# A change to a kernel

A Trainium2 kernel in raw Bass. Each change is traced through the code before it is run; then its result is given, and at the end why.

## The inputs

From the reference program:

~~~python
D_MODEL = 1024
BATCH = 1
SEQ = 1024
DEPTH = 2
D_CONV = 512
CONV_WIDTH = 31
N_HEADS = 8
D_HEAD_OUT = 64
D_ATTN = N_HEADS * D_HEAD_OUT
D_MIX = D_CONV + D_ATTN
Q_LORA = 256
KV_LORA = 128
N_IDX_HEADS = 8
D_IDX = 64
TOPK_MAX = 256
N_BUCKETS = 32
MAX_DISTANCE = 128
Q_BLOCK = 128
EPS = 1e-6
SPLIT_SIZES = (D_CONV, D_CONV, D_CONV, Q_LORA, KV_LORA, D_IDX, N_IDX_HEADS, D_ATTN)
D_IN_PROJ = sum(SPLIT_SIZES)
DEPTH_2 = 1
D_RG = D_MODEL
RG_BLOCK_W = 256
RG_BLOCKS = D_RG // RG_BLOCK_W
CONV_W = 4
RG_C = 8.0
HG_EXPAND = 128
HG_HEADS = D_MODEL // HG_EXPAND
HG_DK = HG_EXPAND
HG_DV = D_MODEL // HG_HEADS
HG_CHUNK = 32
F_MIN = 1e-30
D_FF = 4 * D_MODEL
NORM_EPS = 1e-6
SPLIT_SIZES_2 = (D_RG, D_RG, HG_HEADS * HG_DK, HG_HEADS * HG_DK, HG_HEADS * HG_DV, HG_HEADS * HG_DV, D_MODEL, D_MODEL)
D_IN = sum(SPLIT_SIZES_2)
SPLIT_POINTS = tuple(np.cumsum(SPLIT_SIZES_2)[:-1].tolist())
_drawn_inputs = setup_inputs
def setup_inputs(seed=0):
    out = dict(first_inputs(seed))
    for name, value in second_inputs(seed + 1).items():
        if name != "x":
            out[name + "_2"] = value
    return out
def setup_inputs(seed=0):
    import zlib
    import numpy as np
    out = dict(_drawn_inputs(seed))
    spreads = {}
    factors = {'conv_b': 2.841,
     'conv_ln_b': 3.891,
     'q_norm_g': 3.692,
     'norm_mix_2': 3.859,
     'b_r_2': 55.567,
     'b_i_2': 28.669,
     'hg_norm_2': 23.253,
     'norm_mlp_2': 12.406,
     'norm_final_2': 7.409,
     'conv_b_2': 5.228}
    for name, (base, spread) in spreads.items():
        noise = np.random.default_rng([zlib.crc32(name.encode()), seed]).standard_normal(out[name].shape)
        drawn = base * np.exp(spread * noise) if base else spread * noise
        out[name] = __import__('jax').numpy.asarray(drawn.astype(out[name].dtype))
    for name, factor in factors.items():
        out[name] = (out[name] * factor).astype(out[name].dtype)
    return out
~~~

## The kernel

This version passes the check below. Parts that the changes do not touch are left out, as marked.

~~~python
from contextlib import ExitStack
import concourse.bass as bass
import concourse.mybir as mybir
import numpy as np
F32, BF16, I32 = mybir.dt.float32, mybir.dt.bfloat16, mybir.dt.int32
ALU, ACT, AX = mybir.AluOpType, mybir.ActivationFunctionType, mybir.AxisListType
P = 128
T = 1024
NT = T // P
D = 1024
KT = D // P
LAYERS = 2
NH = 8
TAPS, TAPS_2 = 31, 4
TOPK = 256
EPS = 1e-6
NEG = -3.0e38
# ... lines 18 to 24 stand in the diff
CHUNKS += [(2, f"{c}{b}") for b in range(4) for c in B_CHUNKS]
CHUNKS += [(2, f"o{j}") for j in range(4)]
MLP = [("up", 0)] + [c for j in range(1, 16) for c in (("up", j), ("dn", j - 1))] + [("dn", 15)]
CHUNKS += [(2, f"{c}{j}") for c, j in MLP]
CHUNK_AT = {c: n for n, c in enumerate(CHUNKS)}
VEC = {}
_at = 0
for _name, _n in [("c", 8), ("g_pre", 16), ("conv_w", 2 * 4 * TAPS), ("conv_b", 8), ("ln_g", 8), ("ln_b", 8),
# ... lines 33 to 41 left out
    big = 16 + (np.log(nf / np.float32(16)) / np.float32(np.log(8.0)) * np.float32(16)).astype(np.int32)
# ... lines 43 to 58 left out
def build(nc, ap, events):
    ctx = ExitStack()
    with ctx:
# ... lines 62 to 71 left out
        s_conv_act = ctx.enter_context(nc.semaphore("conv_act"))
        s_conv_dve = ctx.enter_context(nc.semaphore("conv_dve"))
# ... lines 74 to 78 left out
        s_g_out = [ctx.enter_context(nc.semaphore(f"g_out{i}")) for i in range(4)]
        s_gemm = ctx.enter_context(nc.semaphore("gemm"))
        s_gp_in = ctx.enter_context(nc.semaphore("gp_in"))
# ... lines 82 to 100 left out
        s_qt_hi = ctx.enter_context(nc.semaphore("qt_hi"))
        s_qt_lo = ctx.enter_context(nc.semaphore("qt_lo"))
        s_r2 = ctx.enter_context(nc.semaphore("r2"))
        s_read_act = ctx.enter_context(nc.semaphore("read_act"))
# ... lines 105 to 108 left out
        s_rms = ctx.enter_context(nc.semaphore("rms"))
        s_rs_hi = ctx.enter_context(nc.semaphore("rs_hi"))
        s_rs_lo = ctx.enter_context(nc.semaphore("rs_lo"))
# ... lines 112 to 117 stand in the diff
        s_w_in = [ctx.enter_context(nc.semaphore(f"w_in{i}")) for i in range(RING)]
        s_w_split = ctx.enter_context(nc.semaphore("w_split"))
        s_weigh = ctx.enter_context(nc.semaphore("weigh"))
# ... lines 121 to 132 left out
        readers = (s_act_setup, s_conv_act, s_conv_dve, s_dve_setup, s_dve_step, s_gemm, s_hf, s_hgrn_act, s_hgrn_dve, s_latent_act, s_latent_dve, s_lmax, s_ot_lo, s_pt_lo, s_qt_lo, s_read_act, s_relu, s_weigh, s_x_sum, s_x_y, s_y_half, s_y_tok, s_ya)
# ... lines 134 to 136 left out
        def mark(sem, *what, by=1):
            counts[sem.name] = counts.get(sem.name, 0) + by
            assert (sem.name, *what) not in seen, (sem.name, what)
            seen[(sem.name, *what)] = counts[sem.name]
            return by
        def also(sem, *what):
            seen[(sem.name, *what)] = counts[sem.name]
        def when(sem, *what):
            return events[(sem.name, *what)] if events else 1
        con = sb("con", [P, NCON])
        ident, ones, reverse = con[:, 0:128], con[:, 128:256], con[:, 256:384]
# ... lines 148 to 174 left out
        big = [psum("big0", [P, 1024]), psum("big1", [P, 1024])]
# ... lines 176 to 181 left out
        def take(pe, pool, *what):
            n = turns.get(pool, 0) % len(pools[pool])
            turns[pool] = turns.get(pool, 0) + 1
            before = last_use.get((pool, n))
            if before and events:
                sem, value = events[("read", *before)]
                pe.wait_ge(sems[sem], value)
            last_use[(pool, n)] = what
            slot[what] = n
            return pools[pool][n]
        def freed(sem, *what):
            seen[("read", *what)] = (sem.name, counts[sem.name])
        def tile(pool, *what):
            return pools[pool][slot[what]]
# ... lines 196 to 203 left out
        def v_(name, i, n=1):
            return vec[:, VEC[name] + i:VEC[name] + i + n]
        hT = (ht_hi, ht_lo)
        AP_ = ap
        DIAG = [diag[:, 0, :], diag[:, 1, :]]
        TP = T + TAPS - 1
        X_TOK = fl(0, 8192).rearrange("p (t d) -> p t d", t=NT)
        A_CONV = fl(0, 4 * TP).rearrange("p (c t) -> p c t", c=4)
        ACC = fl(4 * TP, 4096).rearrange("p (c t) -> p c t", c=4)
# ... lines 213 to 233 left out
        RBC = fl(at, 1024)
# ... lines 235 to 249 left out
        HFW = fl(at - 256 - 1024, 1024)
        A_CONV_SQ = fl(0, 4096).rearrange("p (c t) -> p c t", c=4)
        LN_T = [bf(4 * TP, 4096).rearrange("p (c t) -> p c t", c=4), bf(4 * TP + 2048, 4096).rearrange("p (c t) -> p c t", c=4)]
        GB = [fl(at - 256 - 1024 - 1024 - 2048 - 4224 - 4096 + 1024 * i, 1024) for i in range(4)]
        cb = RBC.rearrange("p (k m) -> p k m", k=KT)
        GPR = HFW
        GLD = [HFW, RBC]
        def mask_of(tb):
            return causal[:, P:2 * P] if tb == 0 else causal[:, :] if tb == 1 else score[tb]
        def s_(at, n=1):
            return small[:, at:at + n]
        S_SSQ, S_RSTD, S_SSQ2, S_RSTD2, S_GS, S_W, S_NMX, S_SUM, S_RIN = 0, 8, 16, 24, 32, 96, 160, 162, 164
        S_CNT, S_KEEP, S_T, S_C, S_EPS = 168, 176, 184, 240, 248
# ... lines 263 to 286 left out
        FO = [fl(23552, 1024), fl(24576, 1024)]
        JNK = fl(25600, 1024)
        SP8, NSP8, LB, OLB = [SCOL[:, 8 * i:8 * i + 8] for i in range(4)]
# ... lines 290 to 297 stand in the diff
            sp.dma_start(AP_["xs"][l][i * P:(i + 1) * P, :], PB[i % 2]).then_inc(s_x_out[i % 2], mark(s_x_out[i % 2], l, i, by=16))
        @block.sync
        def _(sp):
            def ada(i):
                l, n, k = ADA_PIECES[i]
                if i >= 8:
                    sp.wait_ge(s_ada_used, when(s_ada_used, i - 8))
                sp.dma_start(ADA[:, i % 8, :], AP_["w_ada"][l, k * P:(k + 1) * P, n * 512:(n + 1) * 512]).then_inc(s_ada_in[i % 8], mark(s_ada_in[i % 8], i, by=16))
            def weights(n):
                if n >= RING:
                    sp.wait_ge(s_w_split, when(s_w_split, n - RING))
                sp.dma_start(stage[:, n % RING, :], AP_["w"][n]).then_inc(s_w_in[n % RING], mark(s_w_in[n % RING], n, by=16))
            sp.dma_start(vec[:, :], AP_["vec"]).then_inc(s_vec_in, mark(s_vec_in, by=16))
            for i in range(8):
                ada(i)
            sp.dma_start(hot[:, :], AP_["hot"]).then_inc(s_hot_in, mark(s_hot_in, by=16))
            sp.dma_start(relb[:, :], AP_["rel_bias"]).then_inc(s_relb_in, mark(s_relb_in, by=16))
            for i in range(NT):
                sp.dma_start(X_TOK[:, i, :], AP_["x"][i * P:(i + 1) * P, :]).then_inc(s_x_in[i], mark(s_x_in[i], 0, i, by=16))
                for j in range(3):
                    ada(8 + 3 * i + j)
                if i == 1:
                    sp.dma_start(con[:, :], AP_["con"]).then_inc(s_con_in, mark(s_con_in, by=16))
                if i == 2:
                    sp.wait_ge(s_act_setup, when(s_act_setup, "bias_row"))
                    sp.dma_start(AP_["rb"], bias_row).then_inc(s_rb_out, mark(s_rb_out, by=16))
                if i == 4:
                    sp.wait_ge(s_rb_out, when(s_rb_out))
                    sp.dma_start(TOEP, bass.AP(AP_["rb"].tensor, 0, [[1, P], [384, NH], [1, 2 * P]])).then_inc(s_toep_in, mark(s_toep_in, by=16))
            for n in range(RING):
                weights(n)
            for l in range(LAYERS):
# ... lines 330 to 343 stand in the diff
                for l in range(LAYERS):
                    if n == (l + 1) * len(L_CHUNKS) + 2:
                        for i in range(NT):
# ... lines 347 to 349 left out
                            else:
                                sp.wait_ge(s_weigh, when(s_weigh, "uv", l, NT - 1, NH - 1))
                                sp.wait_ge(s_turn, when(s_turn, "all", l, NT - 1, NH - 1))
                            src = AP_["x"] if l == 0 else AP_["xs"][l - 1]
                            sp.dma_start(PB[i % 2], src[i * P:(i + 1) * P, :]).then_inc(s_x_old[i % 2], mark(s_x_old[i % 2], l, i, by=16))
# ... lines 355 to 357 left out
                if n == CHUNK_AT[(2, "o2")]:
                    sp.wait_ge(s_hgrn_dve, when(s_hgrn_dve, "y2_f", 3, 1))
                    sp.wait_ge(s_hgrn, when(s_hgrn, "o_ss", 3, 1))
                    for i in range(NT):
                        sp.wait_ge(s_x_out[i % 2], when(s_x_out[i % 2], 1, i))
                        sp.dma_start(XR[:, i, :], AP_["xs"][1][i * P:(i + 1) * P, :]).then_inc(s_x_in[i], mark(s_x_in[i], 2, i, by=16))
# ... lines 364 to 366 left out
            sp.dma_start(NF, AP_["norm_final"].partition_broadcast(P)).then_inc(s_nf_in, mark(s_nf_in, by=16))
            for i in range(NT):
                sp.wait_ge(s_fin, when(s_fin, i))
                sp.dma_start(AP_["out"][i * P:(i + 1) * P, :], FO[i % 2]).then_inc(s_out[i % 2], mark(s_out[i % 2], i, by=16))
# ... lines 371 to 373 left out
        def _(pool):
# ... lines 375 to 377 left out
            for n in range(len(CHUNKS)):
# ... lines 379 to 384 left out
                pool.tensor_tensor(w_lo[:, n % RING, :], stage[:, n % RING, :], w_hi[:, n % RING, :], ALU.subtract).then_inc(s_w_split, mark(s_w_split, n))
        @block.tensor
        def _(pe):
# ... lines 388 to 399 left out
            def ada_cols(l):
                g = take(pe, "big", "ada", l)
                for n in range(4):
                    for k in range(KT):
                        i = ADA_AT[(l, n, k)]
                        pe.wait_ge(s_ada_in[i % 8], when(s_ada_in[i % 8], i))
                        for q in range(4):
                            ins = pe.matmul(g[:, (n * 4 + q) * 8 + k:(n * 4 + q) * 8 + k + 1],
                                            ADA[:, i % 8, q * P:(q + 1) * P], s_(S_C + k),
                                            start=True, stop=True)
                        ins.then_inc(s_ada_used, mark(s_ada_used, i))
                also(s_ada_used, "all", "ada", l)
# ... lines 412 to 433 left out
            def gates(l, c):
                pe.wait_ge(s_w_split, when(s_w_split, CHUNK_AT[(l, f"g{c}")]))
                gemm_f(l, f"g{c}", 0, ("g", l, 2 * c))
                gemm_f(l, f"g{c}", 1, ("g", l, 2 * c + 1))
                chunk_used(l, f"g{c}", s_gemm)
# ... lines 439 to 451 left out
            def ones_sum(key, srcs):
                g = take(pe, "big", *key)
                for half in range(2):
                    for j, s in enumerate(srcs):
                        ins = pe.matmul(g[:, half * 512:(half + 1) * 512], ones, s[:, half * 512:(half + 1) * 512],
                                        start=j == 0, stop=j == len(srcs) - 1)
                ins.then_inc(s_gemm, mark(s_gemm, *key))
            def out_proj(l, yT):
                for c in range(4):
                    pe.wait_ge(s_w_split, when(s_w_split, CHUNK_AT[(l, f"o{c}")]))
# ... lines 462 to 474 left out
            pe.matmul(g[0:NH, 0:384], relb[:, :], hot[:, :], start=True, stop=True).then_inc(s_turn, mark(s_turn, "bias"))
            pe.wait_ge(s_act_setup, when(s_act_setup, "c_act"))
            ada_cols(0)
            pe.wait_ge(s_con_in, when(s_con_in))
            for l in range(LAYERS):
                transpose_x(l)
                pe.wait_ge(s_ht_lo, when(s_ht_lo, "all", l))
                for ct in range(4):
                    pe.wait_ge(s_w_split, when(s_w_split, CHUNK_AT[(l, f"u{ct}")]))
                    gemm_f(l, f"u{ct}", 0, ("uv", l, ct))
                    gemm_f(l, f"u{ct}", 1, ("ug", l, ct))
                    chunk_used(l, f"u{ct}", s_gemm)
                pe.wait_ge(s_w_split, when(s_w_split, CHUNK_AT[(l, "cq")]))
                gemm_f(l, "cq", 0, ("cq", l, 0))
                gemm_f(l, "cq", 1, ("cq", l, 1))
                chunk_used(l, "cq", s_gemm)
                pe.wait_ge(s_w_split, when(s_w_split, CHUNK_AT[(l, "kvk")]))
                gemm_f(l, "kvk", 0, ("kv", l))
                gemm_f(l, "kvk", 1, ("ki", l))
                chunk_used(l, "kvk", s_gemm)
                pe.wait_ge(s_latent_act, when(s_latent_act, "cq_sq", l))
                ones_sum(("cqs", l), [SQ[:, 0:1024], SQ[:, 1024:2048]])
# ... lines 497 to 503 stand in the diff
                for tb in range(NT):
                    for k in range(KT):
# ... lines 506 to 512 stand in the diff
                    ins = pe.transpose(g[:, s * P:(s + 1) * P], RAW[:, s * P:(s + 1) * P], ident)
                ins.then_inc(s_gemm, mark(s_gemm, "kvtok", l))
                pe.wait_ge(s_latent_dve, when(s_latent_dve, "cq_lo", l, 1))
                for n in range(4):
                    g = take(pe, "big", "qi", l, n)
                    for half in range(2):
                        for k in range(2):
                            ins = mm3(pe, g[:, half * 512:(half + 1) * 512],
                                      [x[:, 0, k * 512 + n * P:k * 512 + (n + 1) * P] for x in w],
# ... lines 522 to 531 stand in the diff
                    N = (tb + 1) * P
                    for h in range(NH):
                        g = take(pe, "big", "s", l, tb, h)
                        r0 = (h % 2) * 64
                        for c0 in range(0, N, 512):
                            c1 = min(N, c0 + 512)
# ... lines 538 to 543 stand in the diff
                for n in range(4):
                    gemm_f(l, "pw2", n, ("pw2", l, n), rhs=LN_T, kts=4, cw=512)
                chunk_used(l, "pw2", s_gemm)
# ... lines 547 to 553 stand in the diff
                pe.wait_ge(s_w_split, when(s_w_split, CHUNK_AT[(l, "uq")]))
                pe.wait_ge(s_w_split, when(s_w_split, CHUNK_AT[(l, "uv")]))
                uq, uv = chunk(l, "uq", 2), chunk(l, "uv", 1)
                pe.wait_ge(s_latent_dve, when(s_latent_dve, "kvtok_lo", l))
                steps = [(tb, h) for tb in range(NT) for h in range(NH)]
                def queries(tb):
                    g = take(pe, "big", "qt", l, tb)
                    for h in range(NH):
                        for k in range(2):
                            ins = mm3(pe, g[:, h * P:(h + 1) * P], [x[:, k, h * P:(h + 1) * P] for x in uq],
                                      [x[:, k, tb * P:(tb + 1) * P] for x in CQ], k == 0, k == 1)
                    ins.then_inc(s_gemm, mark(s_gemm, "qt", l, tb))
                def logits(tb, h):
                    N = (tb + 1) * P
                    pe.wait_ge(s_qt_lo, when(s_qt_lo, l, tb))
                    g = take(pe, "big", "lg", l, tb, h)
# ... lines 570 to 731 left out
        def _(act):
# ... lines 733 to 749 left out
            for l in range(LAYERS):
# ... lines 751 to 760 left out
                for ct in range(4):
                    act.wait_ge(s_gemm, when(s_gemm, "uv", l, ct))
                    act.activation(A_CONV[:, ct, TAPS - 1:TP], tile("big", "uv", l, ct)[:, :], ACT.Copy).then_inc(s_read_act, mark(s_read_act, "uv", l, ct))
                    freed(s_read_act, "uv", l, ct)
                    act.wait_ge(s_gemm, when(s_gemm, "ug", l, ct))
                    act.activation(ACC[:, ct, :], tile("big", "ug", l, ct)[:, :], ACT.Sigmoid).then_inc(s_read_act, mark(s_read_act, "ug", l, ct))
# ... lines 767 to 769 left out
                for k in range(2):
                    act.wait_ge(s_gemm, when(s_gemm, "cq", l, k))
                    g = tile("big", "cq", l, k)
                    act.activation(CQ_RAW[:, k, :], g[:, :], ACT.Copy).then_inc(s_latent_act, mark(s_latent_act, "cq_raw", l, k))
                    act.activation(SQ[:, k * T:(k + 1) * T], g[:, :], ACT.Square).then_inc(s_latent_act, mark(s_latent_act, "cq_sq", l, k))
# ... lines 775 to 778 left out
                act.activation(RAW, tile("big", "kv", l)[:, :], ACT.Copy).then_inc(s_latent_act, mark(s_latent_act, "kv_raw", l))
                act.activation(HFW, tile("big", "kv", l)[:, :], ACT.Square).then_inc(s_latent_act, mark(s_latent_act, "kv_sq", l))
                freed(s_latent_act, "kv", l)
                act.wait_ge(s_gemm, when(s_gemm, "ki", l))
                act.activation(RB, tile("big", "ki", l)[:, :], ACT.Copy).then_inc(s_latent_act, mark(s_latent_act, "ki_raw", l))
                act.activation(KID[0], tile("big", "ki", l)[:, :], ACT.Copy).then_inc(s_latent_act, mark(s_latent_act, "ki_hi", l))
# ... lines 785 to 787 left out
                act.activation(RB, tile("big", "cqs", l)[:, :], ACT.Sqrt, scale=1.0 / 256, bias=s_(S_EPS)).then_inc(s_latent_act, mark(s_latent_act, "cq_rms", l))
                freed(s_latent_act, "cqs", l)
                act.wait_ge(s_gemm, when(s_gemm, "kvs", l))
                act.activation(SQ[:, 0:T], tile("big", "kvs", l)[:, :], ACT.Sqrt, scale=1.0 / 128, bias=s_(S_EPS)).then_inc(s_latent_act, mark(s_latent_act, "kv_rms", l))
                freed(s_latent_act, "kvs", l)
                if l == 0:
                    act.wait_ge(s_ada_used, when(s_ada_used, 31))
                else:
                    act.wait_ge(s_weigh, when(s_weigh, "uv", l - 1, NT - 1, NH - 1))
                    act.wait_ge(s_xn, when(s_xn, l, NT - 1))
                def gate(ct, buf):
                    act.wait_ge(s_gemm, when(s_gemm, "g", l, ct))
                    act.activation(buf, tile("big", "g", l, ct)[:, :], ACT.Silu).then_inc(s_read_act, mark(s_read_act, "g", l, ct))
                    freed(s_read_act, "g", l, ct)
                    act.wait_ge(s_read_act, when(s_read_act, "g", l, ct))
                    act.dma_start(AP_["gs"][ct], buf).then_inc(s_g_out[ct % 4], mark(s_g_out[ct % 4], l, ct, by=16))
                gate(0, GB[0])
                gate(1, GB[1])
                for k in range(2):
                    act.wait_ge(s_latent_dve, when(s_latent_dve, "cq_n", l, k))
# ... lines 808 to 839 stand in the diff
                    N = (tb + 1) * P
                    act.wait_ge(s_gemm, when(s_gemm, "s", l, tb, h))
                    if i >= 2:
# ... lines 843 to 854 stand in the diff
                    act.activation(ht_hi[:, n, :], GLD[n % 2], ACT.Copy).then_inc(s_conv_act, mark(s_conv_act, "yc_hi", l, n))
                    if n < 2:
                        act.wait_ge(s_conv_dve, when(s_conv_dve, "yc_lo", l, n))
                        act.dma_start(GLD[n % 2], AP_["gs"][n + 2]).then_inc(s_g_in[n % 2], mark(s_g_in[n % 2], l, n + 2, by=16))
                for c in range(2):
                    for tp in range(4):
                        act.wait_ge(s_gemm, when(s_gemm, "yc", l, c, tp))
                        act.activation(X_TOK[:, 2 * tp:2 * tp + 2, c * 512:(c + 1) * 512], tile("big", "yc", l, c, tp)[:, :].rearrange("p (j c) -> p j c", j=2),
                                       ACT.Copy).then_inc(s_y_half, mark(s_y_half, l, c, tp))
                        freed(s_y_half, "yc", l, c, tp)
                steps = [(tb, h) for tb in range(NT) for h in range(NH)]
                n = len(steps)
                act.wait_ge(s_conv_dve, when(s_conv_dve, "yc_lo", l, 3))
                def queries(tb):
# ... lines 869 to 871 left out
                    act.activation(QT[tb % 2][0], tile("big", "qt", l, tb)[:, :].rearrange("p (h t) -> p h t", h=NH), ACT.Copy,
                                   scale=float(P) ** (-0.5)).then_inc(s_qt_hi, mark(s_qt_hi, l, tb))
                queries(0)
                for i in range(n + 7):
                    if i < n and steps[i][1] == 0:
# ... lines 877 to 879 left out
                        else:
                            for ct in range(4):
                                act.wait_ge(s_g_out[ct], when(s_g_out[ct], l, ct + 4))
                        act.dma_start(GR[tb % 2], AP_["gs"][4:8, :, tb * P:(tb + 1) * P].rearrange("c p t -> p c t")).then_inc(s_gr_in[tb % 2], mark(s_gr_in[tb % 2], l, tb, by=16))
                    if 2 <= i < n + 2:
                        tb, h = steps[i - 2]
                        for q0 in range(0, tb + 1, 4):
# ... lines 887 to 890 left out
                            act.activation(PT[h % 2][0][:, q0 * P:(q0 + m) * P], tile("t", "pt", l, tb, h, q0)[:, 0:m * P], ACT.Copy).then_inc(s_pt_hi, mark(s_pt_hi, l, tb, h, q0))
                    if 4 <= i < n + 4:
                        tb, h = steps[i - 4]
                        act.wait_ge(s_weigh, when(s_weigh, "ov", l, tb, h))
                        if i >= 6:
                            act.wait_ge(s_weigh, when(s_weigh, "uv", l, *steps[i - 6]))
                        act.activation(OT[h % 2][0], tile("o", "o", l, i - 1)[:, 0:P], ACT.Copy).then_inc(s_ot_hi, mark(s_ot_hi, l, tb, h))
# ... lines 898 to 922 left out
                act.activation(out, tile("big", *key)[:, :], func, **kw).then_inc(s_read_act, mark(s_read_act, *key))
# ... lines 924 to 942 left out
                    g = tile("big", "f", b, c)
# ... lines 944 to 956 left out
                    act.activation(VT[:, 2 * tp:2 * tp + 2, :], tile("big", "v", b, tp)[:, :].rearrange("p (j c) -> p j c", j=2)[:, :, 0:256], ACT.Copy).then_inc(s_hgrn_act, mark(s_hgrn_act, "v_in", b, tp))
# ... lines 958 to 1047 left out
        def _(dve):
            steps_ = [0]
            def step(ins):
                steps_[0] += 1
                ins.then_inc(s_dve_step, 1)
                dve.wait_ge(s_dve_step, steps_[0])
# ... lines 1054 to 1058 left out
            def ada(l):
                dve.wait_ge(s_ada_used, when(s_ada_used, "all", "ada", l))
                step(dve.tensor_reduce(s_(S_T, 16), tile("big", "ada", l)[:, 0:128].rearrange("p (n k) -> p n k", k=8), AX.X, ALU.add))
                freed_by_step("ada", l)
                step(dve.tensor_tensor(GSL[l], s_(S_T, 16), v_("b_ada", l * 24, 16), ALU.add))
                dve.scalar_tensor_tensor(GSL[l][:, 8:16], GSL[l][:, 8:16], 1.0, v_("g_pre", l * 8, 8), ALU.add, ALU.mult).then_inc(s_dve_setup, mark(s_dve_setup, "gain", l))
            def freed_by_step(*what):
                seen[("read", *what)] = ("dve_step", steps_[0])
            def gate(l):
                dve.wait_ge(s_ada_used, when(s_ada_used, "all", "gate", l))
                dve.wait_ge(s_b_gate_in, when(s_b_gate_in, l))
                dve.wait_ge(s_gp_in, when(s_gp_in, l))
                step(dve.tensor_tensor(gate_row[:, l, :], gate_row[:, l, :], tile("big", "gate", l)[:, :], ALU.add))
                freed_by_step("gate", l)
                dve.tensor_tensor(gate_row[:, l, :], gate_row[:, l, :], GPR, ALU.mult).then_inc(s_dve_setup, mark(s_dve_setup, "gate_row", l))
# ... lines 1074 to 1079 left out
            def ht_part(l):
                for half in range(2):
                    for kp in range(4):
                        dve.wait_ge(s_gemm, when(s_gemm, "hx", l, half, kp))
                        g = tile("big", "hx", l, half, kp)
                        for kk in range(2):
# ... lines 1086 to 1088 left out
                            dve.tensor_scalar(HF[kk], g[:, kk * 512:(kk + 1) * 512], GSL[l][:, 8 + k:9 + k], GSL[l][:, k:k + 1], ALU.mult, ALU.add).then_inc(s_hf, mark(s_hf, l, half, k))
                        freed(s_hf, "hx", l, half, kp)
                        for kk in range(2):
                            k = 2 * kp + kk
                            dve.wait_ge(s_ht_hi, when(s_ht_hi, l, half, k))
                            dve.tensor_tensor(ht_lo[:, k, half * 512:(half + 1) * 512], HF[kk], ht_hi[:, k, half * 512:(half + 1) * 512], ALU.subtract).then_inc(s_ht_lo, mark(s_ht_lo, l, half, k))
# ... lines 1095 to 1098 left out
            for i in range(NT):
                dve.tensor_scalar(X_TOK[:, i, :], X_TOK[:, i, :], s_(S_RSTD2 + i), None, ALU.mult).then_inc(s_xn, mark(s_xn, 0, i))
            ada(0)
            for l in range(LAYERS):
                dve.wait_ge(s_dve_setup, when(s_dve_setup, "gain", l))
                ht_part(l)
                if l == 0:
                    dve.wait_ge(s_act_setup, when(s_act_setup, "toep_hi"))
                    dve.tensor_tensor(toep_lo[:, :, :], TOEP, toep_hi[:, :, :], ALU.subtract).then_inc(s_dve_setup, mark(s_dve_setup, "toep_lo"))
                dve.memset(A_CONV[:, :, 0:TAPS - 1], 0.0).then_inc(s_dve_setup, mark(s_dve_setup, "pad", l))
                dve.wait_ge(s_dve_setup, when(s_dve_setup, "pad", l))
                def latents():
                    dve.wait_ge(s_latent_act, when(s_latent_act, "ki_hi", l))
                    dve.tensor_tensor(KID[1], RB, KID[0], ALU.subtract).then_inc(s_latent_dve, mark(s_latent_dve, "ki_lo", l))
                    dve.wait_ge(s_latent_act, when(s_latent_act, "cq_rms", l))
                    step(dve.reciprocal(RB, RB))
                    for k in range(2):
                        dve.wait_ge(s_latent_act, when(s_latent_act, "cq_raw", l, k))
                        dve.scalar_tensor_tensor(CQ_RAW[:, k, :], CQ_RAW[:, k, :], v_("qg", l * 2 + k), RB, ALU.mult, ALU.mult).then_inc(s_latent_dve, mark(s_latent_dve, "cq_n", l, k))
                    dve.wait_ge(s_latent_act, when(s_latent_act, "kv_rms", l))
                    step(dve.reciprocal(SQ[:, 0:T], SQ[:, 0:T]))
                    dve.scalar_tensor_tensor(RAW, RAW, v_("kvg", l), SQ[:, 0:T], ALU.mult, ALU.mult).then_inc(s_latent_dve, mark(s_latent_dve, "kv_n", l))
                    for k in range(2):
                        dve.wait_ge(s_latent_act, when(s_latent_act, "cq_hi", l, k))
# ... lines 1123 to 1131 stand in the diff
                    step(dve.tensor_scalar(ACC[:, ct, :], A_CONV[:, ct, 0:T], v_("conv_w", w0), v_("conv_b", l * 4 + ct), ALU.mult, ALU.add))
                    for k in range(1, TAPS):
                        ins = dve.scalar_tensor_tensor(ACC[:, ct, :], A_CONV[:, ct, k:k + T], v_("conv_w", w0 + k), ACC[:, ct, :], ALU.mult, ALU.add)
# ... lines 1135 to 1140 stand in the diff
                dve.wait_ge(s_latent_act, when(s_latent_act, "kvtok_hi", l))
                dve.tensor_tensor(KVK[1], tile("big", "kvtok", l)[:, :].rearrange("p (s c) -> p s c", s=NT), KVK[0], ALU.subtract).then_inc(s_latent_dve, mark(s_latent_dve, "kvtok_lo", l))
# ... lines 1143 to 1165 stand in the diff
                for i, (tb, h) in enumerate(steps):
                    N = (tb + 1) * P
                    w = s_(S_W + tb * 8 + h)
                    dve.wait_ge(s_relu, when(s_relu, l, i))
                    if h == 0:
# ... lines 1171 to 1175 left out
                        step(dve.tensor_tensor(score[tb][:, N - P:N], score[tb][:, N - P:N], causal[:, P:2 * P], ALU.add))
                    else:
                        dve.wait_ge(s_acc, when(s_acc, l, i - 1))
                        dve.scalar_tensor_tensor(score[tb], PB[i % 2][:, 0:N], w, score[tb], ALU.mult, ALU.add).then_inc(s_acc, mark(s_acc, l, i))
# ... lines 1180 to 1182 left out
                cnt = s_(S_CNT, nb)
                def count(thr, op=ALU.is_ge):
                    for j, tb in enumerate(TBS):
# ... lines 1186 to 1191 stand in the diff
                        dve.wait_ge(s_g_in[n % 2], when(s_g_in[n % 2], l, n))
                        dve.wait_ge(s_turn, when(s_turn, "wi", l))
                        dve.tensor_tensor(GLD[n % 2], tile("big", "pw2", l, n)[:, :], GLD[n % 2], ALU.mult).then_inc(s_conv_dve, mark(s_conv_dve, "yc", l, n))
                        freed(s_conv_dve, "pw2", l, n)
                        dve.wait_ge(s_conv_act, when(s_conv_act, "yc_hi", l, n))
                        dve.tensor_tensor(ht_lo[:, n, :], GLD[n % 2], ht_hi[:, n, :], ALU.subtract).then_inc(s_conv_dve, mark(s_conv_dve, "yc_lo", l, n))
                    dve.wait_ge(s_conv_dve, when(s_conv_dve, "yc_lo", l, 3))
                    if l == 0:
                        dve.tensor_copy(cb, s_(S_C, 8).unsqueeze(2).broadcast_to((P, 8, P))).then_inc(s_dve_setup, mark(s_dve_setup, "cb"))
                count(lambda j: 0.0)
                step(dve.tensor_scalar(hit, cnt, TOPK - 0.5, None, ALU.is_ge))
                step(dve.tensor_scalar(u, hit, 31, None, ALU.logical_shift_left))
# ... lines 1204 to 1216 stand in the diff
                    count(lambda j: fbits[:, j:j + 1].bitcast(F32))
                    step(dve.tensor_scalar(hit, cnt, TOPK - 0.5, None, ALU.is_ge))
                    step(dve.copy_predicated(u, hit, cand))
                step(dve.tensor_tensor(fbits, u, flip, ALU.bitwise_xor))
                count(lambda j: fbits[:, j:j + 1].bitcast(F32), ALU.is_gt)
                step(dve.tensor_scalar(s_(S_KEEP, nb), cnt, -1.0, TOPK + 0.5, ALU.mult, ALU.add))
                for j, tb in enumerate(TBS):
# ... lines 1224 to 1227 left out
                    step(dve.tensor_tensor_scan(run, eq, eq, 0.0, ALU.add, ALU.max))
                    step(dve.scalar_tensor_tensor(eq, run, s_(S_KEEP + j), eq, ALU.is_le, ALU.mult))
                    step(dve.scalar_tensor_tensor(eq, score[tb], thr, eq, ALU.is_gt, ALU.add))
                    step(dve.tensor_scalar(score[tb], eq, -1.0, -NEG, ALU.add, ALU.mult))
                steps = [(tb, h) for tb in range(NT) for h in range(NH)]
                n = len(steps)
                def queries(tb):
                    dve.wait_ge(s_qt_hi, when(s_qt_hi, l, tb))
                    dve.scalar_tensor_tensor(QT[tb % 2][1], tile("big", "qt", l, tb)[:, :].rearrange("p (h t) -> p h t", h=NH), float(P) ** (-0.5),
                                             QT[tb % 2][0], ALU.mult, ALU.subtract).then_inc(s_qt_lo, mark(s_qt_lo, l, tb))
                    freed(s_qt_lo, "qt", l, tb)
                queries(0)
                for i in range(n + 8):
                    if 1 <= i <= n:
# ... lines 1242 to 1244 left out
                        dve.tensor_scalar(DIAG[h % 2], ident, s_(S_RIN + h % 2), None, ALU.mult).then_inc(s_diag, mark(s_diag, l, tb, h))
                    if i < n:
# ... lines 1247 to 1251 left out
                        dve.tensor_tensor_reduce(PB[h % 2][:, 0:N], tile("big", "lg", l, tb, h)[:, 0:N], mask_of(tb), 1.0, NEG, ALU.add, ALU.max,
                                                 s_(S_NMX + h % 2)).then_inc(s_lmax, mark(s_lmax, l, tb, h))
                        freed(s_lmax, "lg", l, tb, h)
                        dve.wait_ge(s_lmax, when(s_lmax, l, tb, h))
                        dve.tensor_scalar(s_(S_NMX + h % 2), s_(S_NMX + h % 2), -1.0, None, ALU.mult).then_inc(s_nmx, mark(s_nmx, l, tb, h))
# ... lines 1257 to 1296 left out
                        dve.tensor_tensor(y, y, tile("big", "ya", l, c, tp)[:, :].rearrange("p (j c) -> p j c", j=2), ALU.add).then_inc(s_y_tok, mark(s_y_tok, l, c, tp))
# ... lines 1298 to 1458 left out
                    dve.tensor_tensor(x, x, tile("big", "y", 2, c, tp)[:, :].rearrange("p (j c) -> p j c", j=2)[:, :, 0:256], ALU.add).then_inc(s_x_y, mark(s_x_y, c, tp))
# ... lines 1460 to 1479 left out
                        dve.tensor_tensor(XR[:, t, :], XR[:, t, :], tile("big", "dn", j, t)[:, :], ALU.add).then_inc(s_x_sum, mark(s_x_sum, j, t))
# ... lines 1481 to 1502 left out
        for ct in range(4):
# ... lines 1504 to 1559 left out
~~~

## The check

Each version is built for the chip and then run in the instruction-level simulator with its race detector on. The run must end, and the outputs must be finite and agree with the reference within bounds. A version can fail by a data race, a semaphore race, a deadlock, NaN or inf, wrong values, a read of memory that it has not written, or a refusal by the build. The simulator fills memory that was never written with NaN and refuses most reads of bytes that still belong to an earlier tile.

## Change 1, to the kernel above

~~~diff
--- before.py
+++ after.py
@@ -18,7 +18,7 @@
 CH = 2048
 RING = 3
 DC = 512
-L_CHUNKS = ["u0", "u1", "u2", "u3", "cq", "kvk", "g0", "g1", "qi", "g2", "g3", "pw2", "oc0", "oc1",
+L_CHUNKS = ["u0", "u1", "u2", "u3", "cq", "kvk", "g0", "qi", "g1", "g2", "g3", "pw2", "oc0", "oc1",
             "uq", "uv", "oa0", "oa1"]
 B_CHUNKS = ["xa", "f", "q", "v", "ri", "ga", "ma", "gg", "mb"]
 CHUNKS = [(l, c) for l in range(LAYERS) for c in L_CHUNKS]
@@ -112,6 +112,7 @@
         s_sq = ctx.enter_context(nc.semaphore("sq"))
         s_rb_out = ctx.enter_context(nc.semaphore("rb_out"))
         s_toep_in = ctx.enter_context(nc.semaphore("toep_in"))
+        s_tap = ctx.enter_context(nc.semaphore("tap"))
         s_turn = ctx.enter_context(nc.semaphore("turn"))
         s_vec_in = ctx.enter_context(nc.semaphore("vec_in"))
         s_w_hi_split = ctx.enter_context(nc.semaphore("w_hi_split"))
@@ -290,8 +291,8 @@
         units = [("r", 0), ("i", 0), ("r", 1), ("i", 1)] + [(c, n) for c in ("ga", "ma", "gg", "mb") for n in range(2)]
         FINISH = (10, 11)
         hsteps = [(c, st) for c in range(2) for st in ["diag"] + list(range(7)) + ["tr", "ds", "o", "ss"]]
-        ADA_PIECES = [(0, n, k) for n in range(4) for k in range(KT)] + [(0, n, k) for n in (4, 5) for k in range(KT)]
-        ADA_PIECES += [(1, n, k) for n in range(6) for k in range(KT)]
+        ADA_PIECES = [(l, n, k) for l in range(LAYERS) for n in range(4) for k in range(KT)]
+        ADA_PIECES += [(l, n, k) for l in range(LAYERS) for n in (4, 5) for k in range(KT)]
         ADA_AT = {p: i for i, p in enumerate(ADA_PIECES)}
         def x_out(sp, l, i):
             sp.wait_ge(s_xnew, when(s_xnew, l, i))
@@ -330,14 +331,16 @@
                 sp.dma_start(gate_row[:, l, :], AP_["b_gate"][l:l + 1, :].partition_broadcast(P)).then_inc(s_b_gate_in, mark(s_b_gate_in, l, by=16))
             for n in range(RING, len(CHUNKS)):
                 weights(n)
-                if n == CHUNK_AT[(0, "uq")]:
-                    for ct in range(4):
+                if n == CHUNK_AT[(0, "oc1")]:
+                    for ct in range(2):
                         sp.wait_ge(s_g_out[ct], when(s_g_out[ct], 0, ct))
                     sp.wait_ge(s_gemm, when(s_gemm, "s", 0, NT - 1, NH - 1))
-                    for i in range(32, 96):
-                        if i == 40:
-                            sp.wait_ge(s_conv_dve, when(s_conv_dve, "yc_lo", 0, 3))
-                            sp.dma_start(GPR, AP_["g_post"][0:1, :].partition_broadcast(P)).then_inc(s_gp_in, mark(s_gp_in, 0, by=16))
+                    for i in range(32, 64):
+                        ada(i)
+                if n == CHUNK_AT[(0, "uv")]:
+                    sp.wait_ge(s_conv_dve, when(s_conv_dve, "yc_lo", 0, 3))
+                    sp.dma_start(GPR, AP_["g_post"][0:1, :].partition_broadcast(P)).then_inc(s_gp_in, mark(s_gp_in, 0, by=16))
+                    for i in range(64, 96):
                         ada(i)
                     sp.wait_ge(s_dve_setup, when(s_dve_setup, "gate_row", 0))
                     sp.dma_start(GPR, AP_["g_post"][1:2, :].partition_broadcast(P)).then_inc(s_gp_in, mark(s_gp_in, 1, by=16))
@@ -497,7 +500,6 @@
                 pe.wait_ge(s_latent_act, when(s_latent_act, "kv_sq", l))
                 ones_sum(("kvs", l), [HFW])
                 gates(l, 0)
-                gates(l, 1)
                 pe.wait_ge(s_w_split, when(s_w_split, CHUNK_AT[(l, "qi")]))
                 w = chunk(l, "qi", 1)
                 g = take(pe, "t", "wi", l)
@@ -506,7 +508,6 @@
                         ins = mm3(pe, g[:, tb * 8:tb * 8 + 8], [x[:, k, tb * P:(tb + 1) * P] for x in hT],
                                   [x[:, 0, 1024 + k * 8:1024 + k * 8 + 8] for x in w], k == 0, k == KT - 1)
                 ins.then_inc(s_turn, mark(s_turn, "wi", l))
-                gates(l, 2)
                 pe.wait_ge(s_latent_dve, when(s_latent_dve, "kv_n", l))
                 g = take(pe, "big", "kvtok", l)
                 for s in range(NT):
@@ -522,10 +523,6 @@
                                       [x[:, k, half * 512:(half + 1) * 512] for x in CQ], k == 0, k == 1)
                     ins.then_inc(s_gemm, mark(s_gemm, "qi", l, n))
                 chunk_used(l, "qi", s_gemm)
-                pe.wait_ge(s_conv_dve, when(s_conv_dve, "conv", l, 3))
-                ones_sum(("mean", l), [ACC[:, c, :] for c in range(4)])
-                pe.wait_ge(s_conv_act, when(s_conv_act, "ln_sq", l))
-                ones_sum(("var", l), [A_CONV_SQ[:, c, :] for c in range(4)])
                 pe.wait_ge(s_latent_dve, when(s_latent_dve, "ki_lo", l))
                 pe.wait_ge(s_latent_dve, when(s_latent_dve, "qi_lo", l, 3))
                 for tb in range(2, NT):
@@ -538,6 +535,23 @@
                             ins = mm3(pe, g[:, c0:c1], [x[r0:r0 + 64, h // 2, tb * P:(tb + 1) * P] for x in QI],
                                       [x[r0:r0 + 64, c0:c1] for x in KID], True, True)
                         ins.then_inc(s_gemm, mark(s_gemm, "s", l, tb, h))
+                pe.wait_ge(s_conv_dve, when(s_conv_dve, "gated", l))
+                g = take(pe, "big", "conv", l)
+                for k in range(TAPS):
+                    pe.wait_ge(s_tap, when(s_tap, l, k))
+                    for half in range(2):
+                        ins = pe.matmul(g[:, half * 512:(half + 1) * 512], DIAG[k % 2], A_CONV[:, 3, half * 512 + k:half * 512 + k + 512],
+                                        start=k == 0, stop=k == TAPS - 1)
+                    ins.then_inc(s_gemm, mark(s_gemm, "tap", l, k))
+                pe.wait_ge(s_conv_dve, when(s_conv_dve, "conv", l, 2))
+                pe.wait_ge(s_conv_act, when(s_conv_act, "conv", l, 3))
+                ones_sum(("mean", l), [ACC[:, c, :] for c in range(4)])
+                pe.wait_ge(s_conv_act, when(s_conv_act, "ln_sq", l))
+                ones_sum(("var", l), [A_CONV_SQ[:, c, :] for c in range(4)])
+                if l == 0:
+                    ada_cols(1)
+                gates(l, 1)
+                gates(l, 2)
                 gates(l, 3)
                 pe.wait_ge(s_w_split, when(s_w_split, CHUNK_AT[(l, "pw2")]))
                 pe.wait_ge(s_conv_dve, when(s_conv_dve, "ln_lo", l, 3))
@@ -547,7 +561,6 @@
                 if l == 0:
                     pe.wait_ge(s_dve_setup, when(s_dve_setup, "cb"))
                     ada_gate(0)
-                    ada_cols(1)
                     ada_gate(1)
                 pe.wait_ge(s_conv_dve, when(s_conv_dve, "yc_lo", l, 3))
                 out_half(l, "c", [x[:, 0:4, :] for x in hT])
@@ -808,32 +821,13 @@
                     act.activation(CQ[0][:, k, :], CQ_RAW[:, k, :], ACT.Copy).then_inc(s_latent_act, mark(s_latent_act, "cq_hi", l, k))
                 act.wait_ge(s_latent_dve, when(s_latent_dve, "kv_n", l))
                 act.activation(KVT[0], RAW, ACT.Copy).then_inc(s_latent_act, mark(s_latent_act, "kvt_hi", l))
-                gate(2, GB[2])
-                gate(3, GB[3])
-                for ct in (4, 5):
-                    act.wait_ge(s_g_out[ct - 4], when(s_g_out[ct - 4], l, ct - 4))
-                    gate(ct, GLD[ct % 2])
                 act.wait_ge(s_gemm, when(s_gemm, "kvtok", l))
                 act.activation(KVK[0], tile("big", "kvtok", l)[:, :].rearrange("p (s c) -> p s c", s=NT), ACT.Copy).then_inc(s_latent_act, mark(s_latent_act, "kvtok_hi", l))
                 for n in range(4):
                     act.wait_ge(s_gemm, when(s_gemm, "qi", l, n))
-                    for j in range(4):
+                    for j in range(2):
                         act.wait_ge(s_g_out[j], when(s_g_out[j], l, j))
                     act.activation(QI[0][:, n, :], tile("big", "qi", l, n)[:, :], ACT.Copy).then_inc(s_latent_act, mark(s_latent_act, "qi_hi", l, n))
-                for c in range(4):
-                    act.wait_ge(s_conv_dve, when(s_conv_dve, "ln_c", l, c))
-                    act.activation(A_CONV_SQ[:, c, :], ACC[:, c, :], ACT.Square).then_inc(s_conv_act, mark(s_conv_act, "ln_sq", l, c))
-                also(s_conv_act, "ln_sq", l)
-                act.wait_ge(s_gemm, when(s_gemm, "var", l))
-                act.wait_ge(s_g_out[1], when(s_g_out[1], l, 5))
-                act.activation(RBC, tile("big", "var", l)[:, :], ACT.Sqrt, scale=1.0 / DC, bias=s_(S_EPS)).then_inc(s_conv_act, mark(s_conv_act, "ln_rms", l))
-                freed(s_conv_act, "var", l)
-                for c in range(4):
-                    act.wait_ge(s_conv_dve, when(s_conv_dve, "ln_z", l, c))
-                    act.activation(A_CONV_SQ[:, c, :], ACC[:, c, :], ACT.Silu, scale=v_("ln_g", l * 4 + c), bias=v_("ln_b", l * 4 + c)).then_inc(s_conv_act, mark(s_conv_act, "ln_y", l, c))
-                act.wait_ge(s_conv_act, when(s_conv_act, "ln_y", l, 3))
-                for c in range(4):
-                    act.activation(LN_T[0][:, c, :], A_CONV_SQ[:, c, :], ACT.Copy).then_inc(s_conv_act, mark(s_conv_act, "ln_hi", l, c))
                 act.wait_ge(s_latent_dve, when(s_latent_dve, "cq_lo", l, 1))
                 steps = [(tb, h) for tb in TBS for h in range(NH)]
                 for i, (tb, h) in enumerate(steps):
@@ -843,12 +837,36 @@
                         act.wait_ge(s_acc, when(s_acc, l, i - 2))
                     act.activation(PB[i % 2][:, 0:N], tile("big", "s", l, tb, h)[:, 0:N], ACT.Relu).then_inc(s_relu, mark(s_relu, l, i))
                     freed(s_relu, "s", l, tb, h)
-                act.wait_ge(s_conv_dve, when(s_conv_dve, "ln_z", l, 3))
-                for ct in (6, 7):
-                    act.wait_ge(s_g_out[ct - 6], when(s_g_out[ct - 6], l, ct - 2))
-                    gate(ct, GLD[ct % 2])
+                for k in range(TAPS):
+                    if k >= 2:
+                        act.wait_ge(s_gemm, when(s_gemm, "tap", l, k - 2))
+                    act.activation(DIAG[k % 2], ident, ACT.Copy, scale=v_("conv_w", (l * 4 + 3) * TAPS + k)).then_inc(s_tap, mark(s_tap, l, k))
+                act.wait_ge(s_gemm, when(s_gemm, "tap", l, TAPS - 1))
+                act.activation(ACC[:, 3, :], tile("big", "conv", l)[:, :], ACT.Identity, bias=v_("conv_b", l * 4 + 3)).then_inc(s_conv_act, mark(s_conv_act, "conv", l, 3))
+                freed(s_conv_act, "conv", l)
+                for c in range(4):
+                    act.wait_ge(s_conv_dve, when(s_conv_dve, "ln_c", l, c))
+                    act.activation(A_CONV_SQ[:, c, :], ACC[:, c, :], ACT.Square).then_inc(s_conv_act, mark(s_conv_act, "ln_sq", l, c))
+                also(s_conv_act, "ln_sq", l)
+                act.wait_ge(s_gemm, when(s_gemm, "var", l))
+                act.activation(RBC, tile("big", "var", l)[:, :], ACT.Sqrt, scale=1.0 / DC, bias=s_(S_EPS)).then_inc(s_conv_act, mark(s_conv_act, "ln_rms", l))
+                freed(s_conv_act, "var", l)
+                act.wait_ge(s_gemm, when(s_gemm, "kvs", l))
+                gate(2, HFW)
+                act.wait_ge(s_g_out[2], when(s_g_out[2], l, 2))
+                gate(3, HFW)
+                for c in range(4):
+                    act.wait_ge(s_conv_dve, when(s_conv_dve, "ln_z", l, c))
+                    act.activation(A_CONV_SQ[:, c, :], ACC[:, c, :], ACT.Silu, scale=v_("ln_g", l * 4 + c), bias=v_("ln_b", l * 4 + c)).then_inc(s_conv_act, mark(s_conv_act, "ln_y", l, c))
+                act.wait_ge(s_conv_act, when(s_conv_act, "ln_y", l, 3))
+                for c in range(4):
+                    act.activation(LN_T[0][:, c, :], A_CONV_SQ[:, c, :], ACT.Copy).then_inc(s_conv_act, mark(s_conv_act, "ln_hi", l, c))
+                for ct in range(4, 8):
+                    act.wait_ge(s_g_out[(ct - 1) % 4], when(s_g_out[(ct - 1) % 4], l, ct - 1))
+                    gate(ct, HFW)
                 for n in range(2):
-                    act.wait_ge(s_g_out[n + 2], when(s_g_out[n + 2], l, n + 6))
+                    act.wait_ge(s_g_out[3], when(s_g_out[3], l, 7))
+                    act.wait_ge(s_conv_dve, when(s_conv_dve, "ln_z", l, 3))
                     act.dma_start(GLD[n], AP_["gs"][n]).then_inc(s_g_in[n], mark(s_g_in[n], l, n, by=16))
                 for n in range(4):
                     act.wait_ge(s_conv_dve, when(s_conv_dve, "yc", l, n))
@@ -1123,9 +1141,7 @@
                         dve.tensor_tensor(CQ[1][:, k, :], CQ_RAW[:, k, :], CQ[0][:, k, :], ALU.subtract).then_inc(s_latent_dve, mark(s_latent_dve, "cq_lo", l, k))
                     dve.wait_ge(s_latent_act, when(s_latent_act, "kvt_hi", l))
                     dve.tensor_tensor(KVT[1], RAW, KVT[0], ALU.subtract).then_inc(s_latent_dve, mark(s_latent_dve, "kvt_lo", l))
-                for ct in range(4):
-                    if ct == 3:
-                        latents()
+                for ct in range(3):
                     dve.wait_ge(s_read_act, when(s_read_act, "ug", l, ct))
                     step(dve.tensor_tensor(A_CONV[:, ct, TAPS - 1:TP], A_CONV[:, ct, TAPS - 1:TP], ACC[:, ct, :], ALU.mult))
                     w0 = (l * 4 + ct) * TAPS
@@ -1135,6 +1151,9 @@
                         if k < TAPS - 1:
                             step(ins)
                     ins.then_inc(s_conv_dve, mark(s_conv_dve, "conv", l, ct))
+                dve.wait_ge(s_read_act, when(s_read_act, "ug", l, 3))
+                dve.tensor_tensor(A_CONV[:, 3, TAPS - 1:TP], A_CONV[:, 3, TAPS - 1:TP], ACC[:, 3, :], ALU.mult).then_inc(s_conv_dve, mark(s_conv_dve, "gated", l))
+                latents()
                 dve.wait_ge(s_turn, when(s_turn, "wi", l))
                 dve.tensor_scalar(s_(S_W, 64), tile("t", "wi", l)[:, 0:64], float(NH ** (-0.5) * 64 ** (-0.5)), None, ALU.mult).then_inc(s_latent_dve, mark(s_latent_dve, "w_idx", l))
                 freed(s_latent_dve, "wi", l)
@@ -1143,23 +1162,10 @@
                 freed(s_latent_dve, "kvtok", l)
                 for n in range(4):
                     dve.wait_ge(s_latent_act, when(s_latent_act, "qi_hi", l, n))
-                    for j in range(4):
+                    for j in range(2):
                         dve.wait_ge(s_g_out[j], when(s_g_out[j], l, j))
                     dve.tensor_tensor(QI[1][:, n, :], tile("big", "qi", l, n)[:, :], QI[0][:, n, :], ALU.subtract).then_inc(s_latent_dve, mark(s_latent_dve, "qi_lo", l, n))
                     freed(s_latent_dve, "qi", l, n)
-                dve.wait_ge(s_gemm, when(s_gemm, "mean", l))
-                for c in range(4):
-                    dve.scalar_tensor_tensor(ACC[:, c, :], tile("big", "mean", l)[:, :], -1.0 / DC, ACC[:, c, :], ALU.mult, ALU.add).then_inc(s_conv_dve, mark(s_conv_dve, "ln_c", l, c))
-                freed(s_conv_dve, "mean", l)
-                dve.wait_ge(s_conv_act, when(s_conv_act, "ln_rms", l))
-                step(dve.reciprocal(RBC, RBC))
-                for c in range(4):
-                    dve.wait_ge(s_conv_act, when(s_conv_act, "ln_sq", l, c))
-                    dve.wait_ge(s_conv_dve, when(s_conv_dve, "ln_c", l, c))
-                    dve.tensor_tensor(ACC[:, c, :], ACC[:, c, :], RBC, ALU.mult).then_inc(s_conv_dve, mark(s_conv_dve, "ln_z", l, c))
-                for c in range(4):
-                    dve.wait_ge(s_conv_act, when(s_conv_act, "ln_hi", l, c))
-                    dve.tensor_tensor(LN_T[1][:, c, :], A_CONV_SQ[:, c, :], LN_T[0][:, c, :], ALU.subtract).then_inc(s_conv_dve, mark(s_conv_dve, "ln_lo", l, c))
                 steps = [(tb, h) for tb in TBS for h in range(NH)]
                 dve.wait_ge(s_latent_dve, when(s_latent_dve, "w_idx", l))
                 dve.wait_ge(s_causal_set, when(s_causal_set))
@@ -1186,6 +1192,22 @@
                         N = (tb + 1) * P
                         ins = dve.tensor_scalar(is_over[tb], score[tb], thr(j), 0.0, op, ALU.add, accum_out=cnt[:, j:j + 1])
                     step(ins)
+                def less_mean():
+                    dve.wait_ge(s_gemm, when(s_gemm, "mean", l))
+                    for c in range(4):
+                        dve.scalar_tensor_tensor(ACC[:, c, :], tile("big", "mean", l)[:, :], -1.0 / DC, ACC[:, c, :], ALU.mult, ALU.add).then_inc(s_conv_dve, mark(s_conv_dve, "ln_c", l, c))
+                    freed(s_conv_dve, "mean", l)
+                def scale_to_unit():
+                    dve.wait_ge(s_conv_act, when(s_conv_act, "ln_rms", l))
+                    step(dve.reciprocal(RBC, RBC))
+                    for c in range(4):
+                        dve.wait_ge(s_conv_act, when(s_conv_act, "ln_sq", l, c))
+                        dve.wait_ge(s_conv_dve, when(s_conv_dve, "ln_c", l, c))
+                        dve.tensor_tensor(ACC[:, c, :], ACC[:, c, :], RBC, ALU.mult).then_inc(s_conv_dve, mark(s_conv_dve, "ln_z", l, c))
+                def split_normed():
+                    for c in range(4):
+                        dve.wait_ge(s_conv_act, when(s_conv_act, "ln_hi", l, c))
+                        dve.tensor_tensor(LN_T[1][:, c, :], A_CONV_SQ[:, c, :], LN_T[0][:, c, :], ALU.subtract).then_inc(s_conv_dve, mark(s_conv_dve, "ln_lo", l, c))
                 def gated_convolution():
                     for n in range(4):
                         dve.wait_ge(s_gemm, when(s_gemm, "pw2", l, n))
@@ -1204,13 +1226,19 @@
                 step(dve.tensor_scalar(flip, u, 31, None, ALU.arith_shift_right))
                 step(dve.tensor_scalar(flip, flip, 0x7fffffff, -1, ALU.bitwise_and, ALU.bitwise_xor))
                 for bit in range(30, -1, -1):
-                    if bit == 25:
+                    if bit == 22:
+                        less_mean()
+                    if bit == 19:
+                        scale_to_unit()
+                    if bit == 15:
+                        split_normed()
+                    if bit == 10:
                         gated_convolution()
-                    if l == 0 and bit == 19:
+                    if l == 0 and bit == 6:
                         gate(0)
-                    if l == 0 and bit == 14:
+                    if l == 0 and bit == 17:
                         ada(1)
-                    if l == 0 and bit == 9:
+                    if l == 0 and bit == 3:
                         gate(1)
                     step(dve.tensor_scalar(cand, u, 1 << bit, None, ALU.bitwise_or))
                     step(dve.tensor_tensor(fbits, cand, flip, ALU.bitwise_xor))
~~~

### Trace

**Step 1. Hunks in order.**
- `L_CHUNKS`: `qi` moves from index 8 to 7, and `g1` from 7 to 8.
- `s_tap`: a new semaphore.
- `ADA_PIECES`: 0–31 stay layer 0 columns, 32–63 become layer 1 columns, 64–95 become both gates.
- SP: pieces 32–63 go at `oc1` (13). `GPR` and pieces 64–95 go at `uv` (15).
- PE: gates 1–3, mean and var move after the scores. A 31-tap diagonal convolution is added in a "big" tile, and `ada_cols(1)` moves after var.
- ACT: gates 2–7 go through `HFW`. It builds `DIAG`, evacuates channel tile 3 and does the layer norm after the relus.
- DVE: convolves three tiles and only gates the fourth. The layer norm goes into the bit loop at 22, 19 and 15; `ada(1)` at 17, yc at 10, gates at 6 and 3.

**Step 2. Does the weight ring still match PE order?** The indices are g0=6, qi=7, g1=8, g2=9, g3=10, pw2=11, oc0=12, oc1=13, uq=14, uv=15. PE now consumes g0, qi, g1, g2, g3, pw2, in the same order. `weights(13)` waits for split 10. Assuming the hidden splitter waits for the chunk three back, that needs chunk 7 used, which happens before the scores. The order agrees.

**Step 3. Can SP block PE?** At 13, SP waits for `g_out[0]`, `g_out[1]` and the last score. `ada(40)` waits for use of 32, `ada(63)` for use of 55; both come from `ada_cols(1)`. Ahead of that, the last chunk PE needs is qi. Afterwards `weights(14)` needs chunk 8 used and `weights(15)` chunk 9, both from gates following `ada_cols(1)`. At 15 SP waits for `yc_lo` 3, which needs pw2 (11), already loaded. `ada_gate(0)` waits for `cb`, written after `yc_lo` 3, and its pieces 64–79 follow that same event. `gate_row` 0 then admits the second `GPR`. No cycle through SP.

**Step 4. Does the two-slot "big" rotation deadlock?** In layer 0 the takes are conv, mean, var, ada1, g2, g3.
- var takes conv's slot, freed by ACT's Identity.
- ada1 takes mean's, freed at bit 22.
- g2 takes var's, freed by `ln_rms`.
- g3 takes ada1's, freed at bit 17.

ACT issues `ln_rms`, then gate 2, then blocks in gate 3 until g3. DVE meanwhile needs only `ln_rms` and `ln_sq` at bit 19, then `ada_cols(1)` at 17. Neither requires ACT past gate 3. g3 then proceeds, and only afterwards does bit 15 wait for `ln_hi`. Had `ada(1)` stood below bit 15, ACT and DVE would have locked. With 17 it runs. In layer 1 g2 and g3 take mean's and var's slots. Gates 4–7 and pw2 follow frees by ACT, then `yc` frees at bit 10. The out-projection waits for the gate tiles at 6 and 3, and DVE needs nothing from that projection inside the loop.

**Step 5. Tap loop.** ACT writes `DIAG[0]`, `DIAG[1]`; at k=2 it waits for tap 0, at k=30 for tap 28. PE waits for tap k each time. The moving slice at k=0, half 0 is 0:512; at k=15, half 1 is 527:1039; at k=30, half 1 is 542:1054, exactly TP=1024+30. Each half is one 2 KiB bank. `start=k == 0` falls once per bank and the other bank's start clears only its own; the PSUM page of the Trainium skill gives the bank as the zero region in the free dimension. A diagonal stationary operand multiplies partition p by its weight. The index `(l * 4 + 3) * TAPS + k` equals DVE's `w0 + k`. Bias `conv_b` index l*4+3 agrees too.

**Step 6. Are these operands legal?** Scale and bias are `[P,1]` columns. The Trainium skill's ScalarE page allows per-partition pointer scale and bias, and names copy and identity as functions. Whether the builder restricts `ACT.Copy` with a pointer scale is not stated; bias is put on Identity instead. The declaration of `diag` is not printed, so its dtype cannot be read; `ident` comes from `con`.

**Step 7. Who fills and reuses `A_CONV[3]` and `ACC[3]`?** DVE waits for `pad`, multiplies in place and increments `gated`; PE waits for `gated`. ACT writes `ACC[:, 3]` after the last tap, hence after `gated` read it. PE waits for DVE `conv` 2 and ACT `conv` 3 before mean. `A_CONV_SQ` (floats 0–4095) overlays `A_CONV` (0–4215). Its first write waits for `ln_c`, which waits for mean, which follows all taps and DVE convolutions. Ordered.

**Step 8. Does `A_CONV` now outlive something that overlays it?** It stays live during the scores. `score` and `PB` are used in attention while `X_TOK` (0–8191) holds output halves, so the score path stays off those floats. `LN_T` and `ACC` end at 8312; `LN_T` already lived through the score loop before. No overlap shows.

**Step 9. LN hazards.** `ln_sq` c follows `ln_c` c. `ln_z` waits for both, so ACC is not rewritten under Square. ACT waits for var before `ln_y` replaces the squares PE read. `LN_T[0]` over ACC waits for `ln_y` 3. `RBC` is reciprocated after `ln_rms`; its GLD load waits for `ln_z` 3.

**Step 10. `HFW` recycling.** Gate 2 waits for `kvs`, the PE read of the old squares. Gate 3 waits for `g_out[2]`; gates 4, 5, 6, 7 wait for the stores of 3, 4, 5, 6. The load waits for 7. Before reading `gs[0]` and `gs[1]`, ACT had waited on those stores ahead of `qi_hi`. Every store has landed, so each `g_out` has one DMA in flight. SP's `GPR` waits for `yc_lo` 3, the last GLD reader.

**Step 11. Removed waits on `g_out[2]`, `g_out[3]` before QI.** They protected GB[2] and GB[3], which are no longer written. SP's narrower wait matches. ADA pieces wait for the last score, so PE has finished QI. ADA's exact address is not printed.

**Step 12. Other reads.** yc overwrites `ht_hi` after pw2; PE starts and finishes matmuls in order, so gates 1–3 have read hT. `DIAG` in attention is written by DVE after its mean wait, which covers the taps. Layer 1 taps come after layer 0 attention through the new layer's GEMMs.

**Step 13. Weighing.** No fault was found. The riskiest new access is PE's 31-tap read of `A_CONV[:, 3]`, closed by the wait on `gated`. The closest call is g3 behind ada1, closed by bit 17 preceding 15. Remaining doubt sits in unprinted declarations and builder rules. The forecast is a pass.

Verdict before the run: it passes the check (chance of passing: 80 in 100).

### Result

The version passed the check.

## Why change 1 passed

A near version deadlocked:

~~~text
DeadlockException: Deadlock detected!
simulate(): machine quiescent with 55 timeline(s) still parked — deadlock:
  core 0 I-152: parked on SemWait { wait: SyncWait { sync_type: semaphore, id: 171, ant_name: Some("w_split"), wait_mode: sem_ge_imm, wait_value: Some(12), wait_reg: None }, receive_overhead_ns: 0 }
  core 0 I-21008: parked on SemWait { wait: SyncWait { sync_type: semaphore, id: 127, ant_name: Some("gemm"), wait_mode: sem_ge_imm, wait_value: Some(111), wait_reg: None }, receive_overhead_ns: 8 }
[cut]
~~~

From that version to this one:

~~~diff
--- before.py
+++ after.py
@@ -332,12 +332,14 @@
             for n in range(RING, len(CHUNKS)):
                 weights(n)
-                if n == CHUNK_AT[(0, "uq")]:
+                if n == CHUNK_AT[(0, "oc1")]:
                     for ct in range(2):
                         sp.wait_ge(s_g_out[ct], when(s_g_out[ct], 0, ct))
                     sp.wait_ge(s_gemm, when(s_gemm, "s", 0, NT - 1, NH - 1))
-                    for i in range(32, 96):
-                        if i == 64:
-                            sp.wait_ge(s_conv_dve, when(s_conv_dve, "yc_lo", 0, 3))
-                            sp.dma_start(GPR, AP_["g_post"][0:1, :].partition_broadcast(P)).then_inc(s_gp_in, mark(s_gp_in, 0, by=16))
+                    for i in range(32, 64):
+                        ada(i)
+                if n == CHUNK_AT[(0, "uv")]:
+                    sp.wait_ge(s_conv_dve, when(s_conv_dve, "yc_lo", 0, 3))
+                    sp.dma_start(GPR, AP_["g_post"][0:1, :].partition_broadcast(P)).then_inc(s_gp_in, mark(s_gp_in, 0, by=16))
+                    for i in range(64, 96):
                         ada(i)
                     sp.wait_ge(s_dve_setup, when(s_dve_setup, "gate_row", 0))
~~~

SP, PE and the weight ring form the fragile loop, because `ada_cols(1)` now stands on PE before `gates(l, 1)`. It waits for pieces 32 to 63, which SP interleaves with the weights. `weights(14)` (`uq`) waits for the split of chunk 11 (`pw2`). Through the three-deep ring, that split needs chunk 8 (`g1`) to have been used, so it comes after `ada_cols(1)`. The pieces must therefore leave SP before `weights(14)`. `if n == CHUNK_AT[(0, "oc1")]` ensures this: it follows `weights(13)`, which needs only chunk 10 split and chunk 7 (`qi`) used, before the scores.

The near version issued pieces 32 onward under `CHUNK_AT[(0, "uq")]`, after `weights(14)`. Its message fits. `s_w_split` rises once per chunk, so `w_split` at 12 is chunk 11, the wait in `weights(14)`. The wait for `gemm` at 111 is likely for the first `g1` product: 110 earlier increments are counted if `hx` gives eight. The splitter's wait is not printed.

Gate pieces 64 to 95 wait for `yc_lo` 3, which needs `pw2` but neither `uq` nor `uv`, so placing them at `uv` is safe. The rule comes from the code; the message confirms it.

On a chip. No chip run of this version is shown, and a pass in the simulator leaves that open.

The trace in hindsight. The forecast was right. Step 3 decided it: it put pieces 32 to 63 ahead of `weights(14)`, whose ring wait reaches chunk 8, used only after `ada_cols(1)`. Step 4 closed the other real lock: `ada(1)` at bit 17 frees the tile that g3 takes before bit 15 waits for `ln_hi`. Recounted: `oc1` 13, `uq` 14, `uv` 15, TP 1054, last tap slice 542:1054. One line of step 1 is false, without effect on the forecast: `gates(l, 3)` already stood after the scores, so on PE only gates 1 and 2, mean and var moved there. Step 2 rested on the unprinted splitter wait, which the near run's parked `w_split` supports. The pass settles, for the checker, step 6's doubt over `ACT.Copy` with a pointer scale and the dtype of `diag`, and step 11's over the address of `ADA`.

To carry over. When a consumer moves earlier on one engine, list what its in-order loader must issue first. Follow each ring wait ahead of that load back to the consumer's own queue.
